# A change to a kernel

A Trainium2 kernel in raw Bass. Each change is traced through the code before it is run; then its result is given, and at the end why.

## The inputs

From the reference program:

~~~python
D_MODEL = 1024
BATCH = 1
SEQ = 256
DEPTH = 2
GRID_W = 64
CTX_LEN = 256
EPS = 1e-6
A_WIDTH = 512
A_CONV = 3
B_HEADS = 4
B_DK = 128
B_DV = 128
B_CONV = 3
B_CHUNK = 64
B_QK = B_HEADS * B_DK
B_VW = B_HEADS * B_DV
IN_EVEN = 3 * A_WIDTH + 2 * B_QK + 2 * B_VW + 4 * B_HEADS
MIX_EVEN = A_WIDTH + B_VW
C_HEADS = 8
C_Q_LORA = 384
C_KV_LORA = 256
C_NOPE = 128
C_ROPE = 64
C_VDIM = 128
C_QBLOCK = 128
IN_ODD = C_Q_LORA + C_KV_LORA + C_ROPE
MIX_ODD = C_HEADS * C_VDIM
ROPE_BASE = 10000.0
P_HEADS = 8
P_NKEYS = 128
P_NEXP = P_NKEYS * P_NKEYS
P_DKEY = 128
P_TOPK = 16
P_BLOCK = 128
N_EVEN = (DEPTH + 1) // 2
N_ODD = DEPTH // 2
kernel_name = 'hybrid_conv_deltanet_mla_peer_dit'
~~~

The reference program's inputs, by name, type and shape:

~~~text
x: float32 [1, 256, 1024]
c: float32 [1, 1024]
ctx: float32 [1, 256, 1024]
c_ctx: float32 [1024]
w_mod: float32 [2, 1024, 6144]
b_mod: float32 [2, 6144]
norm1: float32 [2, 1024]
norm2: float32 [2, 1024]
ev_w_in: float32 [1, 1024, 3600]
ev_a_conv: float32 [1, 3, 512]
ev_qkv_conv: float32 [1, 3, 1536]
ev_a_log: float32 [1, 2, 4]
ev_dt_bias: float32 [1, 2, 4]
ev_o_norm: float32 [1, 128]
ev_w_out: float32 [1, 1024, 1024]
od_w_in: float32 [1, 1024, 704]
od_q_norm: float32 [1, 384]
od_kv_norm: float32 [1, 256]
od_w_uq: float32 [1, 384, 1536]
od_w_ukv: float32 [1, 256, 2048]
od_w_out: float32 [1, 1024, 1024]
p_w_q: float32 [2, 1024, 1024]
p_keys: float32 [2, 8, 2, 128, 64]
p_u: float32 [2, 16384, 1024]
p_v: float32 [2, 16384, 1024]
norm_f: float32 [1024]
~~~

## The kernel

This version passes the check below. Parts that the changes do not touch are left out, as marked.

~~~python
from contextlib import ExitStack
import numpy as np
import concourse.bass as bass
from concourse import mybir
F32 = mybir.dt.float32
U32 = mybir.dt.uint32
ALU = mybir.AluOpType
ACT = mybir.ActivationFunctionType
AX = mybir.AxisListType.X
P = 128
D = 1024
KT = D // P
NTOK = 4
# ... lines 14 to 20 left out
PH = 8
NKEY = 128
TOPK = 16
GRID_W = 64
LEVELS = [1, 2, 4, 8, 16, 32, 64]
IDENT, ONES, LE, GT, GE, LT, ZERO = range(7)
LOWER = {s: 7 + i for i, s in enumerate(LEVELS)}
UPPER = {s: 14 + i for i, s in enumerate(LEVELS)}
NCONST = 21
RING = 8
# ... lines 31 to 36 stand in the diff
        self.events = list(events)
        self.at = {e: i + 1 for i, e in enumerate(self.events)}
        assert len(self.at) == len(self.events)
        self.done = 0
    def count(self, event):
        return self.at[event]
    def mark(self, ins, event):
        assert self.events[self.done] == event, (self.events[self.done], event)
# ... lines 45 to 63 stand in the diff
    for q in tiles:
        g += [(n, q, d) for n in ("D", "KK", "AT", "QK") for d in range(2)]
        for lv in LEVELS[1:]:
            g += [("P1", q, d, lv) for d in range(2)]
            if lv == LEVELS[1]:
                g += [("intraT", q, d) for d in range(2)]
# ... lines 70 to 82 left out
def group_names():
# ... lines 84 to 98 left out
    for j in range(5):
        second += [("q1", h) for h in (2 * j, 2 * j + 1) if h < PH]
# ... lines 101 to 105 left out
def weight_loads():
# ... lines 107 to 112 left out
    loads = [(n, last, i % 3) for i, (n, last) in enumerate(loads)]
# ... lines 114 to 119 left out
    return loads + [(n, last, i % 3) for i, (n, last) in enumerate(second)]
def build(nc, T, out):
    with ExitStack() as ctx:
        def sb(name, shape, dt=F32):
            return ctx.enter_context(nc.sbuf_tensor(name, shape, dt))
        def sem(name):
            return ctx.enter_context(nc.semaphore(name))
        consts = sb("consts", [P, NCONST * P])
        x = sb("x", [P, NTOK, D])
        wring = sb("wring", [P, 3 * 4096])
        arena = sb("arena", [P, 28672])
        small = sb("small", [P, 1024])
        conv_w = sb("conv_w", [P, 16, 3])
        hx_cur = sb("hx_cur", [P, D])
        score_cur = sb("score_cur", [P, 2 * NKEY])
        score_left = sb("score_left", [P, 2 * NKEY])
        cand = sb("cand", [P, TOPK * TOPK])
        cand_left = sb("cand_left", [P, TOPK * TOPK])
        onehot = sb("onehot", [P, TOPK * TOPK])
        iota16 = sb("iota16", [P, TOPK])
        top_val = sb("top_val", [P, 2, TOPK])
        top_idx = sb("top_idx", [P, 2, TOPK], U32)
        top_idx_f = sb("top_idx_f", [P, 2, TOPK])
        best = sb("best", [P, TOPK])
# ... lines 144 to 147 left out
        gate_stat = sb("gate_stat", [P, 3])
# ... lines 149 to 154 left out
        diag = sb("diag", [P, RING, P])
        ps = ctx.enter_context(nc.psum_tensor("ps", [P, 8, 512], F32))
        mods = nc.dram_tensor("mods", (2, 2, 6, D), F32, kind="Internal").ap()
        def const(i):
            return consts[:, i * P:(i + 1) * P]
# ... lines 160 to 186 left out
        def mixer_memory(s):
            base, flat = (0, arena) if s == 0 else (0, wring)
            names = ("lg", "A", "gam", "intra", "intraT", "X", "Y", "Bm")
            m = {n: area(base + 1024 * i, 2, 512, of=flat) for i, n in enumerate(names)}
# ... lines 191 to 194 left out
            m["score"] = area(16384 + 4096 * s, 2, PH, 256)
            m["hx2"] = area(24576 + 2048 * s, 2, D)
            if s == 0:
                m |= {"yb": area(15360, 4, 256), "ktok": area(12288, 2, 512), "vtok": area(13312, 2, 512),
                      "P1s": area(16384, 2, 512), "oacc": area(18432, 2, 512), "gate": area(19456, D),
                      "rows": area(17408, 2, 512), "modbc": area(0, 2, D), "hT": area(2048, KT, 256),
                      "qT": area(4096, PH, 256), "keys": area(6144, PH, 256), "osq": area(0, 2, 512)}
            else:
                w = lambda at, *shape: area(at, *shape, of=wring)
                m |= {"yb": area(20480, 4, 256), "ktok": w(10240, 2, 512), "vtok": w(11264, 2, 512),
                      "P1s": w(8192, 2, 512), "oacc": w(9216, 2, 512), "gate": w(8192, D),
                      "rows": w(9216, 2, 512), "modbc": w(10240, 2, D), "hT": w(8192, KT, 256),
                      "qT": area(16384, PH, 256), "keys": w(10240, PH, 256), "osq": w(0, 2, 512)}
# ... lines 208 to 211 left out
        qT = area(4096, PH, 512)
        keysB = area(8192, PH, 256)
        modbcp = area(10240, 2, D)
        score = area(16384, NTOK, PH, 256)
        hx2 = area(24576, NTOK, D)
        ring = area(0, RING, 2 * D)
        peer_gate = area(8192, 2, D, of=wring)
        hbuf1 = area(4096, 2, D)
        modbc1 = [area(16384, 2, D), area(18432, 2, D)]
# ... lines 221 to 227 left out
        vatt = area(20480, NTOK, D)
# ... lines 229 to 235 left out
        gate1 = area(6144, D)
        kdup = area(7168, 128)
        hfin = area(2048, 2, D)
        gain_f = area(0, D, of=wring)
# ... lines 240 to 258 left out
        smax = small[:, 424:440]
        nsmax = small[:, 440:456]
        ssum = small[:, 456:472]
        srec = small[:, 472:488]
        sTin = small[:, 488:504]
# ... lines 264 to 269 stand in the diff
        x_landed = sem("x_landed")
        consts_landed = sem("consts_landed")
        c_landed = sem("c_landed")
        row_landed = [sem(f"mod_bias_landed{i}") for i in range(4)]
        mod_done = sem("mod_chunk_done")
        mod_taken = sem("mod_chunk_taken")
        rows_stored = [sem(f"mod_rows_stored{i}") for i in range(2)]
        bc_names = [("m0", 0), ("m0", 1), ("g0", 0), ("g0", 1), ("p0", 0), ("p0", 1), ("keys0", 0), ("keys0", 1),
                    ("m1", 0), ("m1", 1), ("lat",), ("g1",), ("p1",), ("keys1",), ("pg0",), ("pg1",), ("nf",)]
# ... lines 279 to 285 stand in the diff
        ssq_ready = Order(sem("ssq_ready"), norm_events)
        h_ready = Order(sem("h_ready"), norm_events)
        silu_c = sem("silu_c_ready")
        rows_ready = sem("mod_rows_ready")
        xa_conv = Order(sem("xa_scaled"), [("xa", b) for b in range(4)])
# ... lines 291 to 320 left out
        slot_landed = [sem(f"slot_landed{k}") for k in range(RING)]
        slot_free = sem("slot_free")
        dots_ready = sem("dots_ready")
        coef_ready = sem("coef_ready")
        diag_ready = sem("diag_ready")
        ranked = sem("head_ranked")
# ... lines 327 to 348 stand in the diff
            slot_uses[slot] += 1
            load_at[name] = (slot, slot_uses[slot], last_use[slot])
            last_use[slot] = last
        def weights(eng, name):
            slot, use, _ = load_at[name]
            eng.wait_ge(w_landed[slot], 16 * use)
            return wring[:, slot * 4096:(slot + 1) * 4096]
        def load_weight(sp, name, src):
            slot, _, before = load_at[name]
            if before is not None and before[0] == "mod":
                sp.wait_ge(mod_done, MODS.index(before[1:]) + 1)
            elif before is not None:
                sp.wait_ge(product.sem, product.count(before))
            k, n = src.shape[1], src.shape[2]
            dst = wring[:, slot * 4096:slot * 4096 + k * n].rearrange("p (k n) -> p k n", k=k)
            sp.dma_start(dst, src).then_inc(w_landed[slot], 16)
        def ktiles(w, lo, hi):
            return w.rearrange("(k p) n -> p k n", p=P)[:, :, lo:hi]
        def heads(ap):
# ... lines 368 to 372 left out
        def tok(t):
            return slice(t * P, (t + 1) * P)
# ... lines 375 to 381 left out
        def norm_act(act, stage, t, dst, first):
            e = ssq_ready.count((stage, t)) - 1
            act.wait_ge(*first)
            act_step(nc.scalar.activation(dst, x[:, t, :], ACT.Square, accum_out=ssq[:, e:e + 1]))
            ssq_ready.mark(nc.scalar.activation(rstd[:, e:e + 1], ssq[:, e:e + 1], ACT.Sqrt, bias=eps_col,
                                                scale=1.0 / D), (stage, t))
        def norm_dve(dve, step, stage, t, dst, gain, shift):
# ... lines 389 to 391 left out
            last = nc.vector.scalar_tensor_tensor(out=dst, in0=x[:, t, :], scalar=rstd[:, e:e + 1], in1=gain,
                                                  op0=ALU.mult, op1=ALU.mult)
            if shift is not None:
                step(last)
                last = nc.vector.tensor_tensor(dst, dst, shift, ALU.add)
            h_ready.mark(last, (stage, t))
        def norm_pe(pe, stage, t, src):
            pe.wait_ge(h_ready.sem, h_ready.count((stage, t)))
            for half in range(2):
                name = ("ht", stage, t, half)
                bank = out_bank(pe, name)
                for j in range(4):
                    c = 4 * half + j
                    last = nc.tensor.transpose(bank[:, j * P:(j + 1) * P], src[:, c * P:(c + 1) * P], const(IDENT))
                product.mark(last, name)
        def norm_take(eng, copy, stage, t, half, slot, dst=None):
            bank = in_bank(eng, ("ht", stage, t, half))
            free_bank(copy((hT if dst is None else dst)[:, 4 * half:4 * half + 4, tok(slot)], bank.rearrange("p (k t) -> p k t", k=4)),
                      ("ht", stage, t, half))
        def residual_half(dve, product_name, stage, t, c, gate, rows):
            cols = slice(512 * c, 512 * c + 512)
            bank = in_bank(dve, (product_name, t, c))
            free_bank(nc.vector.tensor_tensor(rows[:, c, :], bank, gate[:, cols], ALU.mult), (product_name, t, c))
            taken(dve, (product_name, t, c))
            last = nc.vector.tensor_tensor(x[:, t, cols], x[:, t, cols], rows[:, c, :], ALU.add)
            if c:
                x_ready.mark(last, (stage, t))
        def peer_scores_pe(pe, layer, tiles, keys_landed):
# ... lines 420 to 423 left out
            for j in range(5):
                for h in (2 * j, 2 * j + 1) if j < 4 else ():
# ... lines 426 to 431 left out
                    product.mark(last, ("q" + layer, h))
                if j:
                    pe.wait_ge(keys_landed, 16)
                for i, t in enumerate(tiles) if j else ():
                    bank = out_bank(pe, ("s" + layer, t, j - 1))
                    for k in range(2):
                        h = 2 * j - 2 + k
                        taken(pe, ("q" + layer, h))
# ... lines 440 to 447 stand in the diff
        def mixer_dma(sp, s):
            m = MEM[s]
            last = 2 * s + 1
            if s == 1:
                sp.wait_ge(product.sem, product.count(("dS", 3, 1)))
                sp.wait_ge(s_ready.sem, s_ready.count((3, 1)))
                sp.wait_ge(osq_ready.sem, osq_ready.count(3))
            for c in range(2):
                load_weight(sp, ("w_out0", s, c), ktiles(T["ev_w_out"], c * 512, (c + 1) * 512))
# ... lines 457 to 464 left out
            for c in range(2):
                load_weight(sp, ("w_q0", s, c), ktiles(T["p_w_q"][0], c * 512, (c + 1) * 512))
# ... lines 467 to 470 left out
            sp.dma_start(m["keys"], T["keys"][0]).then_inc(bc_landed["keys0", s], 16)
        def mixer_act(act, s):
            A_, copy = nc.scalar.activation, nc.scalar.copy
            m = MEM[s]
            tiles = (2 * s, 2 * s + 1)
            for i, t in enumerate(tiles):
                free_bank(copy(m["vtok"][:, i, :], in_bank(act, ("vtok", t))), ("vtok", t))
            yield
            for q in tiles:
                for d in range(2):
                    free_bank(A_(m["gam"][:, d, :], in_bank(act, ("D", q, d)), ACT.Exp), ("D", q, d))
                yield
                yield
                for lv in LEVELS[1:]:
                    for d in range(2):
                        free_bank(copy(m["P1s"][:, d, :], in_bank(act, ("P1", q, d, lv))), ("P1", q, d, lv))
                    if lv == LEVELS[1]:
                        for d in range(2):
                            free_bank(copy(m["intraT"][:, d, :], in_bank(act, ("intraT", q, d))), ("intraT", q, d))
                    yield
                    yield
                for d in range(2):
                    free_bank(copy(m["vn"][:, d, :], in_bank(act, ("vnew", q, d))), ("vnew", q, d))
# ... lines 494 to 496 left out
            act.wait_ge(product.sem, product.count(("dS", 2 * s + 1, 1)))
            for i, t in enumerate(tiles):
                act_step(*[A_(m["osq"][:, i, h * P:(h + 1) * P], m["oacc"][:, i, h * P:(h + 1) * P],
# ... lines 500 to 503 left out
            for i, t in enumerate(tiles):
                free_bank(copy(m["yb"][:, :, tok(i)], heads(in_bank(act, ("ybT", t)))), ("ybT", t))
            yield
            for _ in range(4):
                yield
            for i, t in enumerate(tiles):
                norm_act(act, "p0", t, m["hx2"][:, i, :], (x_ready.sem, x_ready.count(("m0", tiles[1]))))
            yield
            for i, t in enumerate(tiles):
                norm_take(act, copy, "p0", t, 0, i, m["hT"])
            yield
            for j in range(5):
                if j < 4:
                    for h in (2 * j, 2 * j + 1):
                        free_bank(copy(m["qT"][:, h, :], in_bank(act, ("q0", s, h))[:, 0:256]), ("q0", s, h))
                if j:
                    t = tiles[0]
                    free_bank(copy(m["score"][:, 0, 2 * j - 2:2 * j, :],
# ... lines 522 to 526 left out
        def mixer_dve(dve, s):
# ... lines 528 to 544 left out
                free_bank(V.tensor_copy(m["ktok"][:, i, :], in_bank(dve, ("ktok", t))), ("ktok", t))
            scaled_masks(2 * s)
            yield
            for q in tiles:
# ... lines 549 to 575 left out
                for lv in LEVELS[1:]:
# ... lines 577 to 593 left out
                    for d in range(2):
                        for n, mat in (("X", X), ("Y", Y)):
# ... lines 596 to 601 left out
                            dve.sem_inc(xy_ready.sem, 1)
# ... lines 603 to 614 left out
                for d in range(2):
# ... lines 616 to 629 left out
                    dve.sem_inc(s_ready.sem, 1)
# ... lines 631 to 788 left out
        def load_mod_rows(pool, n):
            i, c = MODS[n]
            cols = slice((c % 2) * 512, (c % 2) * 512 + 512)
            for s in range(2):
                pool.dma_start(mod_row[n % 4][s:P:32], quarters(T["b_mod"][i, c // 2, cols])).then_inc(
                    row_landed[n % 4], 16)
                if is_gain(n):
                    pool.dma_start(norm_row[n % 4][s:P:32], quarters(T["norms"][i, c // 6, cols])).then_inc(
# ... lines 797 to 806 left out
        def mod_dve(dve, n):
# ... lines 808 to 817 left out
            dve.sem_inc(rows_ready, 1)
# ... lines 819 to 829 left out
        def first_block(block):
            @block.sync
            def _(sp):
# ... lines 833 to 835 left out
                sp.dma_start(sTin, T["c_cols"]).then_inc(c_landed, 16)
                load_mod(0)
                load_mod(1)
                sp.dma_start(x[:, 0:2, :], T["ctx"].rearrange("(t p) d -> p t d", p=P)).then_inc(x_landed, 16)
# ... lines 840 to 842 left out
                sp.dma_start(x[:, 2:4, :], T["x"].rearrange("(t p) d -> p t d", p=P)).then_inc(x_landed, 16)
# ... lines 844 to 852 left out
            def _(pool):
# ... lines 854 to 856 left out
                pool.dma_start(consts[:, :], T["consts"]).then_inc(consts_landed, 16)
                pool.dma_start(iota16[:, :], T["iota16"]).then_inc(consts_landed, 16)
                pool.dma_start(conv_w[:, :, :], T["conv_w"]).then_inc(consts_landed, 16)
                pool.dma_start(alog, T["a_log"].partition_broadcast(P)).then_inc(consts_landed, 16)
                pool.dma_start(dtb, T["dt_bias"].partition_broadcast(P)).then_inc(consts_landed, 16)
                pool.dma_start(ogain, T["o_norm"].partition_broadcast(P)).then_inc(consts_landed, 16)
# ... lines 863 to 871 left out
            def _(act):
                A_, copy = nc.scalar.activation, nc.scalar.copy
# ... lines 874 to 877 left out
                for t in range(NTOK):
                    if t == 2:
                        act.wait_ge(x_landed, 32)
                    first = (x_landed, 16) if t < 2 else (product.sem, product.count(("ht", "m0", t - 2, 1)))
# ... lines 882 to 920 left out
                act.sem_inc(sp_act, 1)
                whole(mixer_act(act, 0))
            @block.vector
            def _(dve):
# ... lines 925 to 942 left out
                for b in range(4):
# ... lines 944 to 947 left out
                    dve.sem_inc(u_ready.sem, 1)
# ... lines 949 to 954 left out
                def over_length(b):
# ... lines 956 to 961 left out
                    dve.sem_inc(qk_ready, 1)
                for b in range(12):
# ... lines 964 to 967 left out
                    dve.sem_inc(conv_ready.sem, 1)
                    conv_ready.done += 1
# ... lines 970 to 973 left out
                step(V.tensor_tensor(g1, ab[:, :, 0:8], dtb.unsqueeze(1).broadcast_to((P, NTOK, 8)), ALU.add))
                step(V.scalar_tensor_tensor(out=g2, in0=g1, scalar=-1.0, in1=g1, op0=ALU.mult, op1=ALU.min))
                dve.sem_inc(sp_dve, 1)
                step(V.tensor_scalar(g1, g1, 0.0, None, ALU.max))
                dve.wait_ge(sp_act, 4)
                step(V.tensor_tensor(g1, g1, g2, ALU.add))
                step(V.scalar_tensor_tensor(out=gdec, in0=g1, scalar=-1.0,
                                            in1=nexpa.unsqueeze(1).broadcast_to((P, NTOK, 8)),
                                            op0=ALU.mult, op1=ALU.mult))
                dve.sem_inc(sp_dve, 1)
                for n in range(MODS_FIRST, MODS_FIRST + MODS_SECOND):
                    mod_dve(dve, n)
                dve.sem_inc(slot_free, RING)
                dve.sem_inc(peer_taken, 1)
                dve.wait_ge(sp_act, 5)
                step(V.memset(S[:, :, :], 0.0))
                dve.sem_inc(s_ready.sem, 1)
                s_ready.done += 1
                with_mods(mixer_dve(dve, 0), lambda n: mod_dve(dve, n))
            @block.tensor
            def _(pe):
                M = nc.tensor.matmul
                def accumulate(dst, pairs):
                    for i, (l, r) in enumerate(pairs):
# ... lines 998 to 1008 left out
                for b in range(24):
# ... lines 1010 to 1012 left out
                    product.mark(accumulate(bank, [(w[:, k, c:c + P], hT[:, k, :]) for k in range(KT)]), ("proj", b))
                    if 14 <= b < 22:
                        pe.wait_ge(square_ready.sem, square_ready.count(("sq", b - 14)))
                        bank = out_bank(pe, ("sumsq", b - 14))
                        product.mark(M(bank, const(ONES), bgcg[:, b - 14, :], start=True, stop=True),
                                     ("sumsq", b - 14))
                w = weights(pe, ("w_in", 6)).rearrange("p (k n) -> p k n", k=KT)
                for t in range(NTOK):
                    bank = out_bank(pe, ("z", t))
                    product.mark(accumulate(bank, [(hT[:, k, tok(t)], w[:, k, :]) for k in range(KT)]), ("z", t))
# ... lines 1023 to 1026 left out
                product.mark(last, ("ab",))
# ... lines 1028 to 1031 left out
                for j, masks in enumerate((SUM_TO, SUM_REST)):
                    for d in range(2):
                        at = 32 * j + 16 * d
                        M(bank[:, at:at + 16].rearrange("p (t h) -> p t h", t=NTOK), const(masks[d]),
                          gdec[:, :, 4 * d:4 * d + 4], start=True, stop=True)
                product.mark(M(bank[:, 64:96], const(ONES), small[:, 152:184], start=True, stop=True), ("cum",))
                pe.wait_ge(qk_ready, 8)
# ... lines 1039 to 1051 stand in the diff
            act_step(nc.scalar.activation(acts[:, par, g], dots[:, par, g], ACT.Gelu))
            act_step(*[nc.scalar.activation(coef[:, par, k:k + 1], acts[:, par, k:k + 1], ACT.Copy,
                                            scale=gate_cur[:, par, k:k + 1])
                       for k in range(j * GRP, (j + 1) * GRP)])
            for k in range(j * GRP, (j + 1) * GRP):
                nc.scalar.activation(diag[:, k % RING, :], const(IDENT), ACT.Copy,
                                     scale=coef[:, par, k:k + 1]).then_inc(diag_ready, 1)
        def gate_exp_act(act, G):
            act.wait_ge(gmax_ready, G + 1)
            nc.scalar.activation(gate_exp[:, :], best[:, :], ACT.Exp, bias=gate_stat[:, 0:1],
                                 accum_out=gate_stat[:, 1:2]).then_inc(gexp_ready, 1)
        def head_act(act, G, par, rank_next, between=lambda: None):
            act.wait_ge(ranked, G + 1)
            for j in range(GROUPS_OF_HEAD):
                if j in STAGE_AT:
                    between()
# ... lines 1068 to 1116 stand in the diff
            yield
            step(V.tensor_scalar(pos_ab[:, 0, :], best_pos[:, :], 4, None, ALU.logical_shift_right),
                 V.tensor_scalar(pos_ab[:, 1, :], best_pos[:, :], 15, None, ALU.bitwise_and))
            yield
            step(V.tensor_copy(pos_ab_f[:, :, :], pos_ab[:, :, :]))
            yield
            hot = (onehot, cand)
            step(*[V.tensor_tensor(square(hot[i]), iota16[:, :].unsqueeze(1).broadcast_to((P, TOPK, TOPK)),
                                   pos_ab_f[:, i, :].unsqueeze(2).broadcast_to((P, TOPK, TOPK)), ALU.is_equal)
                   for i in range(2)])
            yield
            step(*[V.tensor_tensor(square(hot[i]), square(hot[i]),
                                   top_idx_f[:, i, :].unsqueeze(1).broadcast_to((P, TOPK, TOPK)), ALU.mult)
                   for i in range(2)])
            yield
            step(*[V.tensor_reduce(sel_ab[:, i, :], square(hot[i]), AX, ALU.add) for i in range(2)])
            yield
            dve_step.eng.wait_ge(gexp_ready, G + 1)
            step(V.scalar_tensor_tensor(out=expert_cur[:, par, :], in0=sel_ab[:, 0, :],
                                        scalar=float(NKEY), in1=sel_ab[:, 1, :], op0=ALU.mult, op1=ALU.add),
                 V.reciprocal(gate_stat[:, 2:3], gate_stat[:, 1:2]))
            yield
# ... lines 1139 to 1152 stand in the diff
                dve.wait_ge(slot_landed[slot], (G * (TOPK // RING) + k // RING + 1) * 16)
                ins = nc.vector.tensor_tensor_reduce(
                    out=ring[:, slot, 0:D], in0=ring[:, slot, 0:D], in1=hx_cur[:, :], scale=1.0, scalar=0.0,
                    op0=ALU.mult, op1=ALU.add, accum_out=dots[:, par, k:k + 1])
                if k % GRP == GRP - 1:
# ... lines 1158 to 1221 stand in the diff
        def peer_gate_dma(sp, layer):
            for s in range(2):
                sp.dma_start(peer_gate[:, s, :], mods[layer, s, 5].partition_broadcast(P)).then_inc(
                    bc_landed[f"pg{layer}",], 16)
        def peer_residual_dve(dve, layer, t):
            i = t if layer == 0 else t - 2
            dve.wait_ge(bc_landed[f"pg{layer}",], 32)
            dve.wait_ge(peer_taken, NTOK * layer + i + 2)
            gated.mark(nc.vector.tensor_tensor(hx2[:, i, :], hx2[:, i, :], peer_gate[:, t // 2, :], ALU.mult),
                       (layer, t))
            dve.wait_ge(gated.sem, gated.count((layer, t)))
# ... lines 1233 to 1239 stand in the diff
            def _(sp):
                mixer_dma(sp, 1)
                sp.wait_ge(product.sem, product.count(("s0", 3, 3)))
                peer_gate_dma(sp, 0)
                load_weight(sp, ("w_kv1",), ktiles(T["od_w_in"], QL, QL + KVL + ROPE))
                load_weight(sp, ("w_q_1",), ktiles(T["od_w_in"], 0, QL))
                sp.wait_ge(ranked, 2 * PH)
                for s in range(2):
# ... lines 1248 to 1300 stand in the diff
                    norm_dve(dve, dve_step, "f", t, hfin[:, i, :], gain_f, None)
            @block.sync
            def _(sp):
                peer_gate_dma(sp, 1)
                sp.dma_start(gain_f, T["norm_f"].partition_broadcast(P)).then_inc(bc_landed["nf",], 16)
                for i, t in enumerate(tiles):
# ... lines 1307 to 1309 left out
        def second_block(block):
            SC = float(NOPE + ROPE) ** -0.5
            @block.sync
            def _(sp):
                load_weight(sp, ("w_uq_n",), ktiles(T["uq_nope"], 0, HC * NOPE))
                load_weight(sp, ("w_uq_r",), ktiles(T["uq_rope"], 0, HC * ROPE))
                load_weight(sp, ("w_ukv",), ktiles(T["ukv"], 0, HC * (NOPE + VD)))
                for c in range(2):
                    load_weight(sp, ("w_out1", c), ktiles(T["od_w_out"], c * 512, (c + 1) * 512))
                for c in range(2):
                    load_weight(sp, ("w_q1", c), ktiles(T["p_w_q"][1], c * 512, (c + 1) * 512))
            @block.gpsimd
            def _(pool):
                pool.dma_start(lat_gain[:, 0:QL], T["q_norm"].partition_broadcast(P)).then_inc(bc_landed["lat",], 16)
                pool.dma_start(lat_gain[:, QL:QL + KVL], T["kv_norm"].partition_broadcast(P)).then_inc(bc_landed["lat",], 16)
                pool.dma_start(rope_cs, T["rope"]).then_inc(bc_landed["lat",], 16)
                pool.wait_ge(h_ready.sem, h_ready.count(("m1", 3)))
                pool.dma_start(gate1, mods[1, 1, 2].partition_broadcast(P)).then_inc(bc_landed["g1",], 16)
                pool.dma_start(keysB[:, :, :], T["keys"][1]).then_inc(bc_landed["keys1",], 16)
                pool.wait_ge(product.sem, product.count(("cqT", 3)))
                pool.dma_start(modbcp, mods[1, 1, 3:5].partition_broadcast(P)).then_inc(bc_landed["p1",], 16)
            @block.scalar
            def _(act):
                A_ = nc.scalar.activation
                for t in range(NTOK):
                    first = ((x_ready.sem, x_ready.count(("p0", 3))) if t < 2
                             else (product.sem, product.count(("ht", "m1", t - 2, 1))))
                    norm_act(act, "m1", t, hbuf1[:, t % 2, :], first)
                    if t:
                        norm_take(act, nc.scalar.copy, "m1", t - 1, 0, t - 1)
                norm_take(act, nc.scalar.copy, "m1", 3, 0, 3)
                junk = area(20480, QL)
                for t in range(NTOK):
                    for name, lo, n, i in (("lkv", QL, KVL, 0), ("lq", 0, QL, 1)):
# ... lines 1344 to 1346 left out
                        col = slice(2 * t + i, 2 * t + i + 1)
                        act_step(A_(junk[:, 0:n], bank[:, 0:n], ACT.Square, accum_out=lssq[:, col]))
                        act_step(A_(lrst[:, col], lssq[:, col], ACT.Sqrt, bias=eps_col, scale=1.0 / n))
                        width = KVL + ROPE if name == "lkv" else QL
                        free_bank(nc.scalar.copy(lat[:, t, lo:lo + width], bank[:, 0:width]), (name, t))
                        taken(act, (name, t))
                    act.sem_inc(lsq_ready, 1)
                for t in range(NTOK):
                    bank = in_bank(act, ("ckvT", t))
                    act_step(nc.scalar.copy(krT[0:ROPE, tok(t)], bank[0:ROPE, 256:384]))
                    free_bank(nc.scalar.copy(ckvT[:, :, tok(t)], bank[:, 0:256].rearrange("p (k t) -> p k t", k=2)),
                              ("ckvT", t))
                    if t >= 2:
                        bank = in_bank(act, ("cqT", t))
                        free_bank(nc.scalar.copy(cqT[:, :, tok(t - 2)], bank[:, 0:384].rearrange("p (k t) -> p k t", k=3)),
                                  ("cqT", t))
                for h in range(HC):
                    free_bank(nc.scalar.copy(qnT[:, h, :], in_bank(act, ("qn", h))[:, 0:256]), ("qn", h))
                for t in (2, 3):
                    for g in range(2):
                        bank = in_bank(act, ("qrT", t, g))
                        free_bank(nc.scalar.copy(qrT[0:ROPE, 4 * g:4 * g + 4, tok(t - 2)],
                                                 bank[0:ROPE, :].rearrange("p (h t) -> p h t", h=4)), ("qrT", t, g))
                for h in range(HC):
                    if h % 2 == 0:
                        free_bank(nc.scalar.copy(knT[:, h, :], in_bank(act, ("kn", h))), ("kn", h))
                for t in range(NTOK):
                    free_bank(nc.scalar.copy(vatt[:, t, 0:512], in_bank(act, ("v", t, 0))), ("v", t, 0))
                def turn_probs(u):
                    free_bank(nc.scalar.copy(probT[:, u % 2, :], in_bank(act, ("pT", u))), ("pT", u))
                for u in range(UNITS):
                    bank = in_bank(act, ("sc", u))
                    act.wait_ge(nmax_ready.sem, nmax_ready.count(u))
                    if u >= 3:
                        act.wait_ge(product.sem, product.count(("pT", u - 3)))
# ... lines 1382 to 1387 left out
                for i, t in enumerate((2, 3)):
                    norm_act(act, "p1", t, hx2[:, i, :], (x_ready.sem, x_ready.count(("m1", t))))
# ... lines 1390 to 1396 left out
            def _(dve):
# ... lines 1398 to 1423 left out
                for t in range(NTOK):
# ... lines 1425 to 1435 left out
                    dve.sem_inc(lat_ready.sem, 1)
                for t in (2, 3):
                    step(*rope(qrope[:, t - 2, :], in_bank(dve, ("qr", t)), t - 2, HC, ("qr", t)))
                    dve.sem_inc(qr_ready.sem, 1)
# ... lines 1440 to 1479 left out
            def _(pe):
# ... lines 1481 to 1585 left out
def constants():
# ... lines 1587 to 1590 left out
    consts = np.concatenate([m.astype(np.float32) for m in mats], axis=1)
# ... lines 1592 to 1599 left out
def kernel(**inputs):
# ... lines 1601 to 1603 left out
    consts, iota, rope = constants()
# ... lines 1605 to 1627 left out
    feed, T = {}, {}
    for name, v in arrays.items():
        feed[f"in_{name}"] = np.ascontiguousarray(v)
        T[name] = nc.dram_tensor(f"in_{name}", v.shape, F32, kind="ExternalInput").ap()
# ... lines 1632 to 1635 left out
~~~

## The check

Each version is built for the chip and then run in the instruction-level simulator with its race detector on. The run must end, and the outputs must be finite and agree with the reference within bounds. A version can fail by a data race, a semaphore race, a deadlock, NaN or inf, wrong values, a read of memory that it has not written, or a refusal by the build. The simulator fills memory that was never written with NaN and refuses most reads of bytes that still belong to an earlier tile. The race detector takes semaphore waits and drains, with what follows from them, as order. Queue order serves between TensorE's matmuls and transposes, except in the row-tile case below; on another engine it does not order a compute instruction's write after an earlier compute instruction's read, whatever the distance. It also counts as data races, when nothing orders them, two engines on one PSUM bank and 32-partition quadrant, reads included; two matmuls from different row tiles of one tiling mode into one bank and quadrant; and two Pool instructions in which different Q7 cores both read or both write the same 16 partitions, the cores being counted from each operand's start partition. A wait on an engine's compute instruction covers its earlier compute instructions. Most reads of SBUF or PSUM bytes last written under another tensor's name are refused, padding included.

## Change 1, to the kernel above

~~~diff
--- before.py
+++ after.py
@@ -31,6 +31,8 @@
 GRP = 2
 SLOTS = PH * TOPK
 NBANK = 6
+NBANK_SUMS = 4
+HALF = P // 2
 class Order:
     def __init__(self, sem, events):
         self.sem = sem
@@ -45,19 +47,13 @@
         self.done += 1
         ins.then_inc(self.sem, 1)
 class Steps:
-    def __init__(self, eng, sem, waited):
-        self.eng, self.sem, self.waited, self.base, self.n = eng, sem, waited, 0, 0
-    def start(self, base):
-        self.base, self.n = base, 0
-    def __call__(self, *instructions, apart=False):
+    def __init__(self, eng, sem):
+        self.eng, self.sem, self.n = eng, sem, 0
+    def __call__(self, *instructions):
         for ins in instructions:
             ins.then_inc(self.sem, 1)
             self.n += 1
-        self.eng.wait_ge(self.sem, self.base + self.n)
-        if apart:
-            self.wait_apart()
-    def wait_apart(self):
-        self.eng.sem_inc(self.waited, 1)
+        self.eng.wait_ge(self.sem, self.n)
 def mixer_groups(s):
     tiles = (2 * s, 2 * s + 1)
     g = [(n, t) for t in tiles for n in ("ktok", "vtok")]
@@ -264,6 +260,7 @@
         eps_col = small[:, 504:505]
         ogain = small[:, 512:640]
         GROUPS = group_names()
+        N_FIRST = GROUPS.index(("ktok", 2))
         product = Order(sem("product_done"), GROUPS)
         bank_free = [sem(f"bank_free{b}") for b in range(NBANK)]
         w_landed = [sem(f"w_landed{i}") for i in range(3)]
@@ -279,7 +276,6 @@
         bc_landed = {n: sem("landed_" + "_".join(map(str, n))) for n in bc_names}
         act_steps = sem("act_steps")
         dve_steps = sem("dve_steps")
-        pool_steps = sem("pool_steps")
         norm_events = ([("m0", t) for t in range(NTOK)] + [("p0", t) for t in range(NTOK)]
                        + [("m1", t) for t in range(NTOK)] + [("p1", t) for t in (2, 3)]
                        + [("f", t) for t in (2, 3)])
@@ -327,22 +323,31 @@
         gmax_ready = sem("gate_max_ready")
         gexp_ready = sem("gate_exp_ready")
         peer_taken = sem("peer_tile_taken")
+        crossed = sem("peer_crossed_half_ready")
         gated = Order(sem("gated_sum_ready"), [(0, t) for t in range(NTOK)] + [(1, t) for t in (2, 3)])
+        place_of, uses = {}, [0] * NBANK
+        for i, name in enumerate(GROUPS):
+            bank = i % NBANK if i < N_FIRST else (i - N_FIRST) % NBANK_SUMS
+            place_of[name] = (bank, uses[bank])
+            uses[bank] += 1
         def bank_of(name):
-            return (product.count(name) - 1) % NBANK
+            return place_of[name][0]
         def out_bank(pe, name):
-            n = product.count(name) - 1
-            if n >= NBANK:
-                pe.wait_ge(bank_free[n % NBANK], n // NBANK)
-            return ps[:, n % NBANK, :]
+            bank, before = place_of[name]
+            if before:
+                pe.wait_ge(bank_free[bank], before)
+            return ps[:, bank, :]
         def in_bank(eng, name):
             eng.wait_ge(product.sem, product.count(name))
             return ps[:, bank_of(name), :]
         def free_bank(ins, name):
             ins.then_inc(bank_free[bank_of(name)], 1)
         def taken(eng, name):
-            n = product.count(name) - 1
-            eng.wait_ge(bank_free[n % NBANK], n // NBANK + 1)
+            bank, before = place_of[name]
+            eng.wait_ge(bank_free[bank], before + 1)
+        def sum_banks_taken(pe):
+            for bank in range(NBANK_SUMS, NBANK):
+                pe.wait_ge(bank_free[bank], uses[bank])
         LOADS = weight_loads()
         load_at, slot_uses, last_use = {}, [0, 0, 0], [None, None, None]
         for name, last, slot in LOADS:
@@ -440,8 +445,7 @@
                         last = nc.tensor.matmul(bank[:, 256 * k:256 * k + 256], qT[:, h, tok(i)], keysB[:, h, :],
                                                 start=True, stop=True)
                     product.mark(last, ("s" + layer, t, j - 1))
-        pool_step, act_step, dve_step = (Steps(e, s, sem("waited_" + n)) for e, s, n in (
-            (nc.gpsimd, pool_steps, "pool"), (nc.scalar, act_steps, "act"), (nc.vector, dve_steps, "dve")))
+        act_step, dve_step = Steps(nc.scalar, act_steps), Steps(nc.vector, dve_steps)
         def wait_stored(eng, n):
             for m in (n - 1, n):
                 eng.wait_ge(rows_stored[m % 2], 32 * (m // 2 + 1))
@@ -1039,13 +1043,23 @@
                 pe.wait_ge(silu_ready.sem, 12)
                 with_mods(mixer_pe(pe, 0), lambda n: mod_pe(pe, n))
         GROUPS_OF_HEAD = TOPK // GRP
+        def rows_of(i):
+            return slice(i * HALF, (i + 1) * HALF)
+        def sum_bank(i, c):
+            return NBANK_SUMS + 2 * i + c
+        def sum_of(i, o):
+            return ps[rows_of(o), sum_bank(i, 0):sum_bank(i, 0) + 2, :]
         def sums_pool(pool, G, par, k, table):
             pool.wait_ge(slot_free, G * TOPK + k + 1)
-            pool_step.wait_apart()
             nc.gpsimd.indirect_dma_start(
                 ring[:, k % RING, :], None, table,
                 bass.IndirectOffsetOnAxis(ap=expert_cur[:, par, k:k + 1], axis=0),
             ).then_inc(slot_landed[k % RING], 16)
+        def sums_of_heads_pool(pool, heads, table):
+            for G in heads:
+                pool.wait_ge(ranked, G + 1)
+                for k in range(TOPK):
+                    sums_pool(pool, G, G % 2, k, table)
         def sums_act(act, G, par, j):
             g = slice(j * GRP, (j + 1) * GRP)
             act.wait_ge(dots_ready, G * GROUPS_OF_HEAD + j + 1)
@@ -1068,49 +1082,73 @@
                 sums_act(act, G, par, j)
                 if j == 2 and rank_next:
                     gate_exp_act(act, G + 1)
+        def rows_of(i):
+            return slice(i * HALF, (i + 1) * HALF)
+        def sum_bank(i, c):
+            return 4 + 2 * i + c
+        def sum_of(i, o):
+            return ps[rows_of(o), sum_bank(i, 0):sum_bank(i, 0) + 2, :]
         def tile_sum_act(act, T_, place):
             act.wait_ge(slot_free, (T_ + 1) * SLOTS + RING)
-            nc.scalar.copy(arena[:, place].rearrange("p (a b) -> p a b", a=2), ps[:, 6:8, :]).then_inc(peer_taken, 1)
+            total = place.rearrange("p (a b) -> p a b", a=2)
+            for i in range(2):
+                nc.scalar.copy(total[rows_of(i)], sum_of(i, 1 - i)).then_inc(crossed, 1)
+        def tile_sum_dve(dve, T_, place):
+            dve.wait_ge(crossed, 2 * T_ + 2)
+            total = place.rearrange("p (a b) -> p a b", a=2)
+            dve_step(*[nc.vector.tensor_tensor(total[rows_of(i)], sum_of(i, i), total[rows_of(i)], ALU.add)
+                       for i in range(2)])
+            dve.sem_inc(peer_taken, 1)
         def tile_open_pe(pe, T_):
             pe.wait_ge(peer_taken, T_ + 1)
+            sum_banks_taken(pe)
             for c in range(2):
-                nc.tensor.matmul(ps[:, 6 + c, :], const(ZERO), consts[:, 0:512], start=True, stop=True)
+                for i in range(2):
+                    for o in range(2):
+                        nc.tensor.matmul(ps[rows_of(o), sum_bank(i, c), :], const(ZERO)[rows_of(i), 0:HALF],
+                                         consts[rows_of(i), 0:512], start=True, stop=True)
         def head_pe(pe, G, between=lambda: None):
-            for k in range(TOPK):
-                if k % GRP == 0 and k // GRP in STAGE_AT:
+            for j in range(GROUPS_OF_HEAD):
+                if j in STAGE_AT:
                     between()
-                pe.wait_ge(diag_ready, G * TOPK + k + 1)
+                if j == 0 and G % PH == 0:
+                    tile_open_pe(pe, G // PH)
+                pe.wait_ge(diag_ready, G * TOPK + GRP * j + GRP)
                 for c in range(2):
-                    last = nc.tensor.matmul(ps[:, 6 + c, :], diag[:, k % RING, :],
-                                            ring[:, k % RING, D + 512 * c:D + 512 * c + 512],
-                                            start=False, stop=True, skip_group_check=True)
-                last.then_inc(slot_free, 1)
+                    for i in range(2):
+                        for s in range(GRP):
+                            slot, o = (GRP * j + s) % RING, (i + s) % 2
+                            last = nc.tensor.matmul(ps[rows_of(o), sum_bank(i, c), :],
+                                                    diag[rows_of(i), slot, rows_of(i)],
+                                                    ring[rows_of(i), slot, D + 512 * c:D + 512 * c + 512],
+                                                    start=False, stop=True, skip_group_check=True)
+                last.then_inc(slot_free, GRP)
         def square(mat):
             return mat[:, :].rearrange("p (a b) -> p a b", a=TOPK)
         def rank_dve(G, n, par):
             V, step = nc.vector, dve_step
-            step(V.tensor_copy(score_cur[:, :], arena[:, bass.ds(n * 256 + 16384, 256)]), apart=True)
+            step(V.tensor_copy(score_cur[:, :], arena[:, n * 256 + 16384:n * 256 + 16640]))
             yield
             both = [(p, score_cur[:, p * NKEY:(p + 1) * NKEY], score_left[:, p * NKEY:(p + 1) * NKEY])
                     for p in range(2)]
-            step(*[V.max(top_val[:, p, 0:8], cur) for p, cur, _ in both], apart=True)
+            step(*[V.max(top_val[:, p, 0:8], cur) for p, cur, _ in both])
             yield
             step(*[V.max_index(top_idx[:, p, 0:8], top_val[:, p, 0:8], cur) for p, cur, _ in both],
-                 *[V.match_replace(left, top_val[:, p, 0:8], cur, -3e38) for p, cur, left in both], apart=True)
-            yield
-            step(*[V.max(top_val[:, p, 8:16], left) for p, _, left in both], apart=True)
+                 *[V.match_replace(left, top_val[:, p, 0:8], cur, -3e38) for p, cur, left in both])
+            yield
+            step(*[V.max(top_val[:, p, 8:16], left) for p, _, left in both])
             yield
             step(*[V.max_index(top_idx[:, p, 8:16], top_val[:, p, 8:16], left) for p, _, left in both],
                  V.tensor_tensor(square(cand), top_val[:, 0, :].unsqueeze(2).broadcast_to((P, TOPK, TOPK)),
                                  top_val[:, 1, :].unsqueeze(1).broadcast_to((P, TOPK, TOPK)), ALU.add))
             yield
-            step(V.tensor_copy(top_idx_f[:, :, :], top_idx[:, :, :]), V.max(best[:, 0:8], cand[:, :]), apart=True)
+            step(V.tensor_copy(top_idx_f[:, :, :], top_idx[:, :, :]), V.max(best[:, 0:8], cand[:, :]))
             yield
             step(V.max_index(best_pos[:, 0:8], best[:, 0:8], cand[:, :]),
                  V.match_replace(cand_left[:, :], best[:, 0:8], cand[:, :], -3e38),
-                 V.tensor_scalar(gate_stat[:, 0:1], best[:, 0:1], -1.0, None, ALU.mult), apart=True)
-            yield
-            step(V.max(best[:, 8:16], cand_left[:, :]), apart=True)
+                 V.tensor_scalar(gate_stat[:, 0:1], best[:, 0:1], -1.0, None, ALU.mult))
+            yield
+            step(V.max(best[:, 8:16], cand_left[:, :]))
             dve_step.eng.sem_inc(gmax_ready, 1)
             yield
             step(V.max_index(best_pos[:, 8:16], best[:, 8:16], cand_left[:, :]))
@@ -1139,14 +1177,14 @@
             step(V.tensor_scalar(gate_cur[:, par, :], gate_exp[:, :], gate_stat[:, 2:3], None, ALU.mult))
             dve_step.eng.sem_inc(ranked, 1)
             yield
-        RANK = 31
         RANK_SLOTS = range(1, 9)
         STAGE_AT = (0, 4, 6)
+        SUM_AT = 3
         def tile_start_dve(T_, place):
-            if not (isinstance(T_, int) and T_ == 0):
+            if T_:
                 dve_step.eng.wait_ge(dots_ready, T_ * (PH * GROUPS_OF_HEAD))
-            dve_step(nc.vector.tensor_copy(hx_cur[:, :], arena[:, place]))
-        def head_dve(dve, G, n, par, rank_next, between=lambda: None):
+            dve_step(nc.vector.tensor_copy(hx_cur[:, :], place))
+        def head_dve(dve, G, n, par, rank_next, between=lambda: None, sum_before=lambda: None):
             rank = rank_dve(G + 1, n + 1, 1 - par)
             for k in range(TOPK):
                 slot = k % RING
@@ -1158,64 +1196,13 @@
                     ins.then_inc(dots_ready, 1)
                     if k // GRP in STAGE_AT:
                         between()
+                if k == SUM_AT:
+                    sum_before()
                 if rank_next and k in RANK_SLOTS:
                     next(rank)
                     next(rank)
         def tile_place(i):
-            return bass.ds(i * D + 24576, D)
-        def loop_act(act, tiles, T0, G0, last):
-            n = len(tiles)
-            start = act_step.base + act_step.n
-            per_pair = 2 * GROUPS_OF_HEAD * (1 + GRP)
-            def pair(i, hp, follows):
-                act_step.start(start + (i * 4 + hp) * per_pair)
-                for par in range(2):
-                    head_act(act, G0 + i * PH + hp * 2 + par, par, follows or par == 0)
-                assert act_step.n == per_pair
-            with act.Fori(0, n - 1) as i:
-                with act.Fori(0, 4) as hp:
-                    pair(i, hp, True)
-                tile_sum_act(act, i + T0, tile_place(i + tiles[0]))
-            with act.Fori(0, 3) as hp:
-                pair(n - 1, hp, True)
-            pair(n - 1, 3, not last)
-            tile_sum_act(act, n - 1 + T0, tile_place(n - 1 + tiles[0]))
-        def loop_pe(pe, tiles, T0, G0):
-            with pe.Fori(0, len(tiles)) as i:
-                tile_open_pe(pe, i + T0)
-                with pe.Fori(0, PH) as h:
-                    head_pe(pe, G0 + i * PH + h)
-        def loop_pool(pool, tiles, G0, table):
-            with pool.Fori(0, len(tiles)) as i:
-                with pool.Fori(0, 4) as hp:
-                    for par in range(2):
-                        G = G0 + i * PH + hp * 2 + par
-                        pool.wait_ge(ranked, G + 1)
-                        for k in range(TOPK):
-                            sums_pool(pool, G, par, k, table)
-        def loop_dve(dve, tiles, G0, n0, before_last_tile, before_last_pair):
-            n = len(tiles)
-            T0 = G0 // PH
-            start = dve_step.base + dve_step.n
-            per_tile = 1 + PH * RANK
-            def pair(i, hp, follows):
-                dve_step.start(start + i * per_tile + 1 + hp * (2 * RANK))
-                for par in range(2):
-                    h = i * PH + hp * 2 + par
-                    head_dve(dve, G0 + h, n0 + h, par, follows or par == 0)
-                assert dve_step.n == (2 * RANK if follows else RANK), dve_step.n
-            with dve.Fori(0, n - 1) as i:
-                dve_step.start(start + i * per_tile)
-                tile_start_dve(i + T0, tile_place(i + tiles[0]))
-                with dve.Fori(0, 4) as hp:
-                    pair(i, hp, True)
-            before_last_tile()
-            dve_step.start(start + (n - 1) * per_tile)
-            tile_start_dve(n - 1 + T0, tile_place(n - 1 + tiles[0]))
-            with dve.Fori(0, 3) as hp:
-                pair(n - 1, hp, True)
-            before_last_pair()
-            pair(n - 1, 3, False)
+            return hx2[:, i, :]
         def first_rank_dve(G, n):
             for _ in rank_dve(G, n, 0):
                 pass
@@ -1233,7 +1220,6 @@
             x_ready.mark(nc.vector.tensor_tensor(x[:, t, :], x[:, t, :], hx2[:, i, :], ALU.add), (f"p{layer}", t))
         def sums_and_mixer(block):
             table = T["experts0"]
-            HEADS = 2 * PH
             def weave(stages):
                 return lambda: next(stages, None)
             @block.sync
@@ -1248,53 +1234,64 @@
                     sp.dma_start(modbc1[s], mods[1, s, 0:2].partition_broadcast(P)).then_inc(bc_landed["m1", s], 16)
             @block.gpsimd
             def _(pool):
-                for G in range(HEADS):
-                    pool.wait_ge(ranked, G + 1)
-                    for k in range(TOPK):
-                        sums_pool(pool, G, G % 2, k, table)
-                loop_pool(pool, (2, 3), HEADS, table)
+                sums_of_heads_pool(pool, range(4 * PH), table)
             @block.scalar
             def _(act):
                 between = weave(mixer_act(act, 1))
-                for G in range(HEADS):
-                    head_act(act, G, G % 2, True, between)
+                for G in range(4 * PH):
+                    head_act(act, G, G % 2, G < 4 * PH - 1, between)
                     if G % PH == PH - 1:
                         tile_sum_act(act, G // PH, tile_place(G // PH))
-                loop_act(act, (2, 3), 2, HEADS, True)
             @block.tensor
             def _(pe):
                 between = weave(mixer_pe(pe, 1))
-                for G in range(HEADS):
-                    if G % PH == 0:
-                        tile_open_pe(pe, G // PH)
+                for G in range(4 * PH):
                     head_pe(pe, G, between)
-                loop_pe(pe, (2, 3), 2, HEADS)
             @block.vector
             def _(dve):
                 between = weave(mixer_dve(dve, 1))
-                for G in range(HEADS):
+                def sum_before(t):
+                    return lambda: tile_sum_dve(dve, t - 1, tile_place(t - 1))
+                for G in range(4 * PH):
+                    t = G // PH
+                    if G == 3 * PH:
+                        for done in (0, 1):
+                            peer_residual_dve(dve, 0, done)
+                    if G == 4 * PH - 2:
+                        peer_residual_dve(dve, 0, 2)
                     if G % PH == 0:
-                        tile_start_dve(G // PH, tile_place(G // PH))
-                    head_dve(dve, G, G, G % 2, True, between)
-                loop_dve(dve, (2, 3), HEADS, HEADS, lambda: [peer_residual_dve(dve, 0, t) for t in (0, 1)],
-                         lambda: peer_residual_dve(dve, 0, 2))
+                        tile_start_dve(t, tile_place(t))
+                    head_dve(dve, G, G, G % 2, G < 4 * PH - 1, between,
+                             sum_before(t) if t and G % PH == 0 else lambda: None)
+                tile_sum_dve(dve, 3, tile_place(3))
                 peer_residual_dve(dve, 0, 3)
         def last_sums(block):
             tiles, G0, T0 = (2, 3), 4 * PH, 4
             @block.gpsimd
             def _(pool):
-                loop_pool(pool, (0, 1), G0, T["experts1"])
+                sums_of_heads_pool(pool, range(G0, 6 * PH), T["experts1"])
             @block.scalar
             def _(act):
-                loop_act(act, (0, 1), T0, G0, True)
+                for G in range(G0, 6 * PH):
+                    head_act(act, G, G % 2, G < 6 * PH - 1)
+                    if G % PH == PH - 1:
+                        tile_sum_act(act, G // PH, tile_place(G // PH - T0))
                 for i, t in enumerate(tiles):
                     norm_act(act, "f", t, hfin[:, i, :], (x_ready.sem, x_ready.count(("p1", t))))
             @block.tensor
             def _(pe):
-                loop_pe(pe, (0, 1), T0, G0)
+                for G in range(G0, 6 * PH):
+                    head_pe(pe, G)
             @block.vector
             def _(dve):
-                loop_dve(dve, (0, 1), G0, 0, lambda: None, lambda: peer_residual_dve(dve, 1, 2))
+                for G in range(G0, 6 * PH):
+                    if G == 6 * PH - 2:
+                        peer_residual_dve(dve, 1, 2)
+                    if G % PH == 0:
+                        tile_start_dve(G // PH, tile_place(G // PH - T0))
+                    head_dve(dve, G, G - G0, G % 2, G < 6 * PH - 1, sum_before=(
+                        lambda: tile_sum_dve(dve, T0, tile_place(0))) if G == 5 * PH else lambda: None)
+                tile_sum_dve(dve, T0 + 1, tile_place(1))
                 peer_residual_dve(dve, 1, 3)
                 dve.wait_ge(bc_landed["nf",], 16)
                 for i, t in enumerate(tiles):
~~~

### Trace

1. The hunks in order:
   - Constants `NBANK_SUMS = 4` and `HALF = 64` are added.
   - `Steps` loses `start`, `apart` and the `waited_*` increments.
   - `N_FIRST` is added, and `pool_steps` goes.
   - The semaphore `crossed` is added. `place_of` and `uses` give product groups 6 banks before `("ktok", 2)` and 4 after. `sum_banks_taken` is added.
   - `rows_of`, `sum_bank`, `sum_of` and `sums_of_heads_pool` are added.
   - `tile_sum_act` splits its copy, `tile_sum_dve` is new, and `tile_open_pe` and `head_pe` use 64x64 tiles in banks 4 to 7.
   - `rank_dve` drops `apart`, and its score slice becomes static.
   - `tile_start_dve`, `head_dve` and `tile_place` change, and the four `loop_*` functions go.
   - `sums_and_mixer` and `last_sums` become straight code.

2. Arithmetic of the tiled sum. `ps[rows_of(o), sum_bank(i, c), :]` takes `diag[rows_of(i), slot, rows_of(i)]`, the 64x64 diagonal block of token half i. For s=0, o=i. For s=1, o=1-i. Half 0 therefore has its even k on partitions 0-63 and its odd k on 64-127, both in banks 4 and 5. Half 1 has its even k on 64-127 and its odd k on 0-63, in banks 6 and 7. `tile_sum_act` writes `total[rows_of(i)]` from `sum_of(i, 1 - i)`, the odd part. `tile_sum_dve` adds `sum_of(i, i)`, the even part. Each of the 128 slots of a tile is counted once.

3. Do two row tiles ever meet in one bank and quadrant? Row tile 0 writes banks 4+0+c = 4,5 and row tile 1 writes 4+2+c = 6,7, in the opening as in the sums. Column tiles o=0 and o=1 share a bank but not a quadrant, and for each i they come from one row tile. The bank index carries i, so the collision cannot occur.

4. Accumulation bits. The opening runs `start=True` for all 8 combinations (c, i, o). By the Trainium skill's PSUM page, such a matmul clears the bank's bits over only the quadrants written, then sets those it writes. The o=1 opening leaves the o=0 bits alone. All 512 columns are written with zero times consts, which is finite, and every later `start=False` matmul adds.

5. Banks 4 and 5 were product banks. Could a late reader still hold one? `place_of` counts 6 banks only below `N_FIRST`; afterwards `(i - N_FIRST) % 4` gives 0 to 3. `uses[4]` and `uses[5]` are then the whole number of first-part groups in those banks, and `pe.wait_ge(bank_free[bank], uses[bank])` waits for every one to be freed. For banks 0 to 3, `before` is the running count, so restarting the rotation at 0 keeps the waits exact.

6. Do four banks deadlock the products? In the peer scores, q0,q1,q2,q3 take the four banks in turn. s(t0) needs q0 freed, and ACT frees it at j=0. s(t1) needs q1, likewise. q4 needs q2, which ACT frees at j=1 before it waits for s(t0). The `ht` transposes of two tiles are four groups. For D,D,KK,KK,AT,AT,QK,QK, AT needs D, freed by ACT's `gam` step, and QK needs KK. P1,P1,intraT,intraT are four groups, all freed inside one ACT step. The DVE and PE lines for KK, AT and the attention units are left out; the printed lines show no cycle.

7. Tile hand-over. `peer_taken` is 1 after the first block. `tile_open_pe(T_)` waits T_+1, and `tile_sum_dve(T)` brings it to T+2. For T=1: PE finishes head 7 with `slot_free` = 8+128 = 136, which equals ACT's (0+1)*128+8. ACT makes two copies, so `crossed` = 2. DVE in head 8 waits 2*0+2 at k=3. Can DVE reach k=3 while PE waits at the opening? Slots for k=0..7 of head 8 need `slot_free` up to 8*16+8 = 136, reached already. k=8 needs 137, but DVE signals at k=3.

8. The woven stage at that head: PE calls `between()` before `tile_open_pe`, and DVE calls its own after k=1, before `sum_before` at k=3. Had PE opened first, DVE's stage could wait for a product behind the opening. In this order PE's stage comes first, and ACT enters its stage after `tile_sum_act(0)`, which needs only finished sums. No cycle appears.

9. Ring counts with the increment of 2. `last.then_inc(slot_free, GRP)` follows k=2j and 2j+1. Pool's wait for k=8 of head G is 16G+9; after group 0 the value is 8+16G+2 = 16G+10. Middle trip k=11: wait 16G+12, met after group 1. The last matmul is row tile 1, while the refill also overwrites rows read by row tile 0. The TensorE page says MATMULs finish in program order, and a wait on an instruction covers earlier ones. `diag_ready` is awaited at 16G+2j+2, both diagonals. Rewriting `diag` is ordered through slot free, landing and dots.

10. SBUF and PSUM access in the totals. ACT writes `hx2[:, i, :]` after `slot_free` at the tile's end, which follows all dots and hence the `tile_start_dve` copy. DVE reads after both `crossed` marks, and its two adds are waited by `dve_step` before `peer_taken` rises. ACT and DVE never read the sum banks together. Operands are [64, 2, 512] fp32 starting at partition 0 or 64. The DVE add has one PSUM input and one SBUF input. The memory pages place no bar on an ACT copy between halves.

11. Residuals. At G=24, tiles 0 and 1 need `peer_taken` 2 and 3; tile 1's sum came in head 16. At G=30, tile 2 needs 4, given in head 24 at k=3. Tile 3 needs 5, after the final sum. In layer 1, T=4 opens at 5, T=5 at 6, and residuals wait 6 and 7. `crossed` ends at 12, with the last wait 2*5+2 = 12.

12. Removed loops. Step counts now run on in `n`, so the waits equal the totals. Scores for n=31 end at 31*256+16640 = 24576, the end of the score area. The extra `between()` calls after head 15 use `next(stages, None)` and are harmless once exhausted. `tile_start_dve` keeps its wait T_*64 before overwriting `hx_cur`. The second `rows_of`, `sum_bank` and `sum_of` repeat the first with 4 = `NBANK_SUMS`.

13. Weighing: no certain fault appears. The riskiest new access is the two row tiles accumulating into PSUM; `return NBANK_SUMS + 2 * i + c` keeps them in different banks, and `sum_banks_taken` covers the earlier owners of banks 4 and 5. The remainder of doubt lies in unprinted product order with four banks and in the builder's view of half-array operands. The forecast is a pass.

Verdict before the run: it passes the check (chance of passing: 83 in 100).

### Result

The version passed the check. It also gave the right result on a Trainium2 chip.

## Why change 1 passed

A near version deadlocked:

~~~text
DeadlockException: Deadlock detected!
simulate(): machine quiescent with 18 timeline(s) still parked — deadlock:
  core 0 I-12289: parked on SemWait { wait: SyncWait { sync_type: semaphore, id: 100, ant_name: Some("product_done"), wait_mode: sem_ge_imm, wait_value: Some(267), wait_reg: None }, receive_overhead_ns: 7 }
  core 0 I-3715: parked on SemWait { wait: SyncWait { sync_type: semaphore, id: 100, ant_name: Some("product_done"), wait_mode: sem_ge_imm, wait_value: Some(296), wait_reg: None }, receive_overhead_ns: 0 }
[cut]
~~~

From that version to this one:

~~~diff
--- before.py
+++ after.py
@@ -1112,4 +1112,6 @@
                 if j in STAGE_AT:
                     between()
+                if j == 0 and G % PH == 0:
+                    tile_open_pe(pe, G // PH)
                 pe.wait_ge(diag_ready, G * TOPK + GRP * j + GRP)
                 for c in range(2):
@@ -1245,6 +1247,4 @@
                 between = weave(mixer_pe(pe, 1))
                 for G in range(4 * PH):
-                    if G % PH == 0:
-                        tile_open_pe(pe, G // PH)
                     head_pe(pe, G, between)
             @block.vector
@@ -1282,6 +1282,4 @@
             def _(pe):
                 for G in range(G0, 6 * PH):
-                    if G % PH == 0:
-                        tile_open_pe(pe, G // PH)
                     head_pe(pe, G)
             @block.vector
~~~

The change moves the `peer_taken` increment from ACT to DVE. `tile_sum_dve` runs in a tile's first head after `if k == SUM_AT`, at k=3, and DVE's own `between()` comes earlier, at k=1. PE must therefore issue its mixer stage before it waits for the previous tile's sum.

In `head_pe`, `between()` stands above `if j == 0 and G % PH == 0:` and `tile_open_pe(pe, G // PH)`. At head 8 PE gives its stage's products, then waits for `peer_taken` 2. DVE passes its stage, reaches k=3 and raises it. The slots to k=3 are already free: Pool needs at most 8*16+4 = 132, and `slot_free` is 136.

The near version called `tile_open_pe` before `head_pe`. PE then waits for DVE's sum, while DVE's stage waits for a product that PE would issue only after the opening. The message shows waits on `product_done` for 267 and 296; likely one is a stage wait of this kind, though no engine is named. The rule comes from the code: each engine runs its queue in order, and the two waits form a cycle. In the kernel before the change ACT raised `peer_taken` in `tile_sum_act`, ahead of its next stage, so opening first was safe.

The trace in hindsight. The forecast was right. Steps 7 and 8 decided it: step 8 tested the opposite order and named the cycle that the near version then met. Recounted: `slot_free` 136 at the end of head 7, the wait 16G+12 met after group 1, the last `crossed` wait 12, and the score end 24576. Step 6 rested partly on left-out DVE and PE lines, and step 13 kept the product order with four banks and the half-array operands as doubts. The build, the simulator run and the correct chip result settle these for this version.

To carry over. When a change moves a semaphore increment to another engine's queue, list what that engine must wait for before it, and check that the waiting engine issues those products before its own wait, above all where stages are woven between.
